# A change to a kernel

A Trainium2 kernel in raw Bass for eight cores. Each change is traced through the code before it is run; then its result is given, and at the end why.

## The inputs

From the reference program:

~~~python
D_MODEL = 1024
BATCH = 16
SEQ = 2048
DEPTH = 1
HEAD_DIM = 64
HEADS_PER_GROUP = 4
DILATION_GROUPS = ((128, 1), (512, 4), (2048, 16))
N_ATT_GROUPS = len(DILATION_GROUPS)
N_ATT_HEADS = N_ATT_GROUPS * HEADS_PER_GROUP
ATT_WIDTH = N_ATT_HEADS * HEAD_DIM
ATT_OUT_WIDTH = HEADS_PER_GROUP * HEAD_DIM
BLOCK = 128
POOL_WINDOWS = (2, 4, 8, 16)
N_POOL_GROUPS = len(POOL_WINDOWS)
POOL_WIDTH = D_MODEL
POOL_GROUP_WIDTH = POOL_WIDTH // N_POOL_GROUPS
IN_WIDTH = 3 * ATT_WIDTH + POOL_WIDTH + 2 * D_MODEL
D_FF = -(-8 * D_MODEL // (3 * 256)) * 256
N_ADA = 6
DEEPNORM_ALPHA = (2.0 * DEPTH) ** 0.25
DEEPNORM_BETA = (8.0 * DEPTH) ** -0.25
LN_EPS = 1e-5
kernel_name = "hybrid_dilated_attn_pool_deepnorm_adaln"
def setup_inputs(seed: int = 0) -> dict:
    key = jax.random.key(seed)
    ks = jax.random.split(key, 20)
    f32 = jnp.float32
    nrm = lambda k, shape, s: jax.random.normal(k, shape, f32) * s
    w_in = nrm(ks[3], (DEPTH, D_MODEL, IN_WIDTH), D_MODEL ** -0.5)
    w_in = w_in.at[:, :, 2 * ATT_WIDTH:3 * ATT_WIDTH].multiply(DEEPNORM_BETA)
    return {
        "x": nrm(ks[0], (BATCH, SEQ, D_MODEL), 1.0),
        "c": nrm(ks[1], (BATCH, D_MODEL), 1.0),
        "w_ada": nrm(ks[2], (DEPTH, D_MODEL, N_ADA * D_MODEL), 0.5 * D_MODEL ** -0.5),
        "b_ada": nrm(ks[4], (DEPTH, N_ADA * D_MODEL), 0.02),
        "w_in": w_in,
        "w_branch_att": nrm(ks[5], (DEPTH, ATT_OUT_WIDTH, D_MODEL), ATT_OUT_WIDTH ** -0.5),
        "w_pool_group": nrm(ks[6], (DEPTH, N_POOL_GROUPS, POOL_GROUP_WIDTH, POOL_GROUP_WIDTH), POOL_GROUP_WIDTH ** -0.5),
        "pool_scale": 1.0 + nrm(ks[7], (DEPTH, POOL_WIDTH), 0.1),
        "w_branch_pool": nrm(ks[8], (DEPTH, POOL_WIDTH, D_MODEL), POOL_WIDTH ** -0.5),
        "w_out": nrm(ks[9], (DEPTH, D_MODEL, D_MODEL), DEEPNORM_BETA * D_MODEL ** -0.5),
        "ln1_g": 1.0 + nrm(ks[10], (DEPTH, D_MODEL), 0.02),
        "ln1_b": nrm(ks[11], (DEPTH, D_MODEL), 0.02),
        "w_gate": nrm(ks[12], (DEPTH, D_MODEL, D_FF), D_MODEL ** -0.5),
        "w_up": nrm(ks[13], (DEPTH, D_MODEL, D_FF), D_MODEL ** -0.5),
        "w_down": nrm(ks[14], (DEPTH, D_FF, D_MODEL), DEEPNORM_BETA * D_FF ** -0.5),
        "ln2_g": 1.0 + nrm(ks[15], (DEPTH, D_MODEL), 0.02),
        "ln2_b": nrm(ks[16], (DEPTH, D_MODEL), 0.02),
    }
~~~

## The kernel

This version passes the check below. Parts that the changes do not touch are left out, as marked.

~~~python
import contextlib
import math
from collections import namedtuple
import numpy as np
import concourse.bass as bass
import concourse.mybir as mybir
from concourse.ap import AP
from concourse.bass_utils import run_bass_kernel_spmd
F32 = mybir.dt.float32
BF16 = mybir.dt.bfloat16
ALU = mybir.AluOpType
AF = mybir.ActivationFunctionType
P = 128
D = 1024
KC = 8
S = 2048
HALF = 1024
NB = 2
N_CORES = 8
DFF = 2816
NFC = 22
ALPHA = 2.0 ** 0.25
LN_EPS = 1e-5
DIL = (1, 4, 16)
NBLK = (16, 4, 1)
POOL_W = (2, 4, 8, 16)
NW = 6
FGROUPS = ((0, 6), (6, 14), (14, 22))
Turn = namedtuple("Turn", "bank full free extra taken")
Load = namedtuple("Load", "slot landed")
def alibi_slopes_np(n):
    def pow2(m):
        start = 2.0 ** (-8.0 / m)
        return [start ** (i + 1) for i in range(m)]
    if math.log2(n).is_integer():
        s = pow2(n)
    else:
        c = 2 ** math.floor(math.log2(n))
        s = pow2(c) + pow2(2 * c)[0::2][: n - c]
    return np.array(sorted(s, reverse=True), dtype=np.float32)
# ... lines 41 to 65 left out
def alternate(units, fills, per):
    out = []
    for u in units:
        out += u
        for _ in range(per):
            if fills:
                out += fills.pop(0)
    return out
def spread(fill, n):
    out = []
    done = 0
    for i in range(n):
        upto = (len(fill) * (i + 1) + n - 1) // n
        out.append(fill[done:upto])
        done = upto
    return out
class WorkOrder:
    def __init__(self):
        self.steps = []
        self.wide = []
        self.halved = []
        self.sums = []
        self.n_units = 0
        fills = []
        for b in range(NB):
            fills = self.sequence(b, fills)
        for f in fills:
            self.put(f)
    def put(self, steps):
        for s in steps:
            if s[0] == "feed":
                self.feed(*s[1:])
            elif s[0] == "paired":
                self.paired(*s[1:])
            elif s[0] == "visit_all":
                while self.wide:
                    self.visit(self.wide, 1)
                for queue in (self.halved, self.sums):
                    if queue:
                        self.visit(queue, len(queue))
            elif s[0] == "visit_to":
                while len(self.wide) > s[1]:
                    self.visit(self.wide, 1)
            else:
                self.steps.append(s)
    def unit(self):
        self.n_units += 1
        return (self.n_units - 1) % 7
    def feed(self, key, m, c0, w, halved):
        queue, step = self.halved if halved else self.wide, ("feed", key, m, c0, w, self.unit())
        self.steps.append(step)
        queue.append((step, halved, m == 0, m == KC - 1))
        if halved and len(queue) > 5:
            self.visit(queue, 3)
        while not halved and len(queue) > 2:
            self.visit(queue, 1)
    def paired(self, key, m, c0, w, halved):
        self.steps.append(("square", key, m, c0, w, self.unit()))
        if m % 2 == 0:
            self.even = self.steps[-1]
            return
        queue, step = self.sums if halved else self.wide, ("pair", key, m // 2, c0, w, self.unit(), self.even, self.steps[-1])
        self.steps.append(step)
        queue.append((step, halved, m == 1, m == KC - 1))
        if halved and len(queue) > 2:
            self.visit(queue, 2)
        while not halved and len(queue) > 1:
            self.visit(queue, 1)
    def visit(self, queue, n):
        self.steps.append(("stat", tuple(queue.pop(0) for _ in range(n))))
    def run(self, units, fills=None, per=1):
        self.put(alternate(units, fills or [], per))
    def qk_units(self, b, ph):
        return [[("qk", b, ph, tt, mc)] for tt in range(4) for mc in range(2)]
    def v_units(self, b, g):
        return [[("v", b, g, pr)] for pr in range(8)]
    def pool_units(self, b, hf, g):
        proj = [[("pp", b, hf, g, gi)] for gi in range(4)]
        band = [[("band", b, hf, g, cc, tq)] for cc in range(2) for tq in range(2)]
        return proj, band
    def sequence(self, b, fills):
# ... lines 147 to 179 left out
                merged.append(f)
                merged += extra[len(extra) * i // 8:len(extra) * (i + 1) // 8]
            dealt += spread(merged, 4)
        pj, bd = zip(*[self.pool_units(b, 0, g) for g in range(4)])
        inv = [[[("rden", b, hp, q)] for q in range(4)] for hp in range(2)]
        mul = [[[("att", b, hp, q)] for q in range(4)] for hp in range(2)]
        tail = spread(pj[0] + pj[1] + bd[0] + pj[2] + bd[1] + pj[3], 6)
        for i in range(4):
            tail[2 + i].append(inv[0][i])
            if i < 3:
                tail[3 + i].append(mul[0][i])
        if b > 0:
            for i in range(2):
                late = spread(fills[4 * i:4 * i + 4] if i == 0 else fills[4:], len(dealt[i]))
                dealt[i] = [f for j, f_ in enumerate(dealt[i]) for f in [f_] + late[j]]
        self.attention(b, dealt + tail)
        if b == 0:
            self.put([("scale2",)])
        self.run(bd[2] + bd[3], [inv[1][0], mul[0][3], inv[1][1], mul[1][0], mul[1][1]], 1)
        fills = [inv[1][2], inv[1][3], mul[1][2], mul[1][3]]
        fills = self.half(b, 0, fills)
        return self.half(b, 1, fills)
    def attention(self, b, fills):
        values = {ph: self.v_units(b, ph // 2 + 1) for ph in (1, 3)}
        for t in range(26):
            fill = list(fills[t])
            if t >= 2:
                po, so = divmod(t - 2, 4)
                self.put([("pv", b, po, 2 * so), ("pv", b, po, 2 * so + 1)])
                if po in values:
                    units = values[po]
                    ready = 8 if so == 3 else 2 * so + 1
                    n = ready - (8 - len(units))
                    fill += units[:n]
                    del units[:n]
            exps = []
            if t < 24:
                ph, sp = divmod(t, 4)
                for pr in (2 * sp, 2 * sp + 1):
                    self.put([("sc", b, ph, pr)])
                    exps += [[("ex", b, ph, pr, e)] for e in range(2)]
            for i in range(max(len(fill), 1, len(exps))):
                if i < len(exps):
                    self.put(exps[i])
                if i < len(fill):
                    self.put(fill[i])
    def merge_units(self, b, hf):
        g = [[("gate", b, hf, m, tt)] for m in range(KC) for tt in range(2)]
        c = [[("close", b, hf, m, tt)] for m in range(KC) for tt in range(2)]
        return [g[0], g[1] + c[0] + c[1]] + [g[i] + c[i] for i in range(2, 16)]
    def mix_units(self, b, hf, tt):
        out = []
        for m in range(KC):
            u = [("wo", b, hf, tt, m)]
            if tt == 1 and m < 2:
                u.append(("visit_to", 1 - m))
            out.append(u + [("paired" if tt == 0 else "feed", (b, hf, 1, tt), m, tt * 512, 512, tt == 1)])
        return out
    def norm1_units(self, b, hf, tt):
        key = (b, hf, 1, tt)
        cen = [("cen", key, m, tt * 512, 512, tt) for m in range(KC)]
        fin = [[("scl", key, m, tt * 512, 512, tt), ("h2", b, hf, m, tt)] for m in range(KC)]
        out = [[cen[0]]]
        for m in range(KC):
            if m + 1 < KC:
                out.append([cen[m + 1]])
            out.append(fin[m])
        return out
    def norm2_units(self, b, hf, part, c0, w, si, lead=1):
        key = (b, hf, 2, part)
        cen = [("cen", key, m, c0, w, si) for m in range(KC)]
        out = [[cen[m]] for m in range(lead - 1)]
        for m in range(KC + 1):
            one = []
            if m > 0:
                one.append(("out", key, m - 1, c0, w))
            if m + lead <= KC:
                one.append(cen[m + lead - 1])
            out.append(one)
            if m < KC:
                out.append([("scl", key, m, c0, w, si)])
        return out
    def early_x(self, b):
        out = []
        for m in range(0, KC, 2):
            out += [[("xearly", b, m)], [("xearly", b, m + 1)]]
            out += [[("hcv", b, m + i, tt)] for i in range(2) for tt in range(4)]
        return out
    def up_block(self, b, hf, tt, before):
        for kk in range(KC):
            self.put([s for f in before.get(kk, []) for s in f])
            if kk < KC - 2:
                self.put([("upk", b, hf, tt, kk)])
        self.put([("upend", b, hf, tt)] + [("up", b, hf, 0, fl, tt) for fl in range(3)])
    def half(self, b, hf, fills):
        last = b == NB - 1 and hf == 1
        mom = lambda nrm, part, si, w=512: ("mom", (b, hf, nrm, part), si, w)
        rstd = lambda nrm, part, si, w=512: ("rstd", (b, hf, nrm, part), si, w)
        if hf == 1:
            pj, bd = zip(*[self.pool_units(b, 1, g) for g in range(4)])
            self.run(pj[0] + pj[1] + bd[0] + pj[2] + bd[1] + pj[3], fills, 1)
            self.run(bd[2] + bd[3])
        merge = self.merge_units(b, hf)
        while fills:
            self.put(merge.pop(0))
            for f in fills[:2]:
                self.put(f)
            fills = fills[2:]
# ... lines 288 to 299 left out
        bg = []
        for fg, (f0, f1) in enumerate(FGROUPS[:-1] if last else FGROUPS):
# ... lines 302 to 336 left out
    def closing(self, b, hf, bg):
        fg = len(FGROUPS) - 1
        nf = FGROUPS[fg][1] - FGROUPS[fg][0]
        mom = lambda part, si, w: ("mom", (b, hf, 2, part), si, w)
        rstd = lambda part, si, w: ("rstd", (b, hf, 2, part), si, w)
# ... lines 342 to 344 left out
        for m in range(KC):
            self.put([("down", b, hf, fg, m, 0, 512), ("paired", (b, hf, 2, 0), m, 0, 512, True)])
        up = [[("up", b, hf, fg, fl, 1)] for fl in range(nf)]
        self.put(up[0] + up[1] + [("visit_all",), mom(0, 0, 512)])
        self.put(up[2] + [rstd(0, 0, 512)])
        bg = self.norm2_units(b, hf, 0, 0, 512, 0)
        self.run(up[3:], bg, 3)
        for q in range(2):
            c0 = 512 + 256 * q
            for m in range(KC):
                self.put([("down", b, hf, fg, m, c0, 256), ("feed", (b, hf, 2, 1 + q), m, c0, 256, False)])
                if q == 0:
                    if bg:
                        self.put(bg.pop(0))
                elif m == 1:
                    self.put([mom(1, 1, 256)])
                elif m == 2:
                    self.put([rstd(1, 1, 256)])
                    bg = self.norm2_units(b, hf, 1, 512, 256, 1, 5)
                elif m > 2:
                    self.put(bg.pop(0))
                    self.put(bg.pop(0))
        self.put([("visit_all",), mom(2, 0, 256), rstd(2, 0, 256)])
        return bg + self.norm2_units(b, hf, 2, 768, 256, 0, 3)
class Counts:
    def __init__(self, steps):
        self.steps = steps
        self.value = {}
        self.taker = {}
        self.before = {}
        self.bank = {}
        self.load = {}
        self.loads_behind = {}
        self.buffer_free = {}
        self.out_flag = {}
        self.gate_place = {}
        self.gate_before = {}
        self.total = {}
        self.place = {s: i for i, s in enumerate(steps)}
        self.count_flags()
        self.count_banks()
        self.count_loads()
    def up_by(self, flag, step, n=1):
        self.total[flag] = self.total.get(flag, 0) + n
        self.value[flag, step] = self.total[flag]
    def count_flags(self):
        swap = 0
        cen, scl, n_out = {}, {}, 0
        ups = []
        for s in self.steps:
# ... lines 395 to 414 left out
                self.up_by("cen", s)
                cen[s[5]] = self.value["cen", s]
            elif k == "scl":
                self.up_by("scl", s)
                scl[s[5]] = self.value["scl", s]
            elif k == "out":
                self.up_by("out", s)
                self.up_by(("do", n_out % 8), s, 16)
                self.out_flag[s] = n_out % 8
                n_out += 1
            elif k == "up":
                ups.append(s)
                self.gate_place[s] = len(ups) % 4
# ... lines 428 to 442 left out
    def count_banks(self):
# ... lines 444 to 447 left out
        at = 0
        def fill(name, takings, hold=False):
            nonlocal at
            while held[at]:
                at = (at + 1) % 8
            bk = at
            at = (at + 1) % 8
            held[bk] = hold
            filled[bk] += 1
            free = taken[bk]
            taken[bk] += takings
            self.bank[name] = Turn(bk, filled[bk], free, extra[bk], taken[bk])
            extra[bk] = None
            return bk
# ... lines 462 to 466 left out
        for s in self.steps:
            k = s[0]
            if k == "upk" and s[4] == 0:
                for fl in range(3):
                    for j in range(2):
                        fill((("up", s[1], s[2], 0, fl, s[3]), j), 1)
            elif k == "stat":
                for fed, halved, first, last in s[1]:
                    key = fed[1]
                    if first and halved:
                        bk = fill((key, 0), 1, True)
                        extra[bk] = ("mean", self.value["mean", moment[key]])
                    elif first:
# ... lines 480 to 502 left out
    def done(self, step):
        n = 0
        while (step, n + 1) in self.bank:
            n += 1
        return self.bank[step, n]
    @staticmethod
    def weights(s):
# ... lines 510 to 522 left out
        if k == "wo":
            return [("wo", s[1], s[2], s[4] // 2)]
        if k == "up" and not (s[1] == NB - 1 and s[2] == 1 and s[3] == len(FGROUPS) - 1):
            return [(n, s[1], s[2], (FGROUPS[s[3]][0] + s[4]) // 2) for n in ("wg", "wu")]
        if k == "upk" and s[4] == 0:
            return [(n, s[1], s[2], c) for c in range(2) for n in ("wg", "wu")]
        if k == "down":
            return [("wd", s[1], s[2], s[3], s[4] // 2)]
        return []
    def count_loads(self):
        wanted, until = [], {}
        for s in self.steps:
            for w in self.weights(s):
                if w not in until:
                    wanted.append(w)
                until[w] = s
        self.wanted = wanted
        self.until = until
        ends = {}
        for w in wanted:
            ends.setdefault(until[w], []).append(w)
        free, landed, held_by = list(range(NW)), [0] * NW, [None] * NW
        self.slot_after = {}
        nxt = 0
        def issue(place):
            nonlocal nxt
            while free and nxt < len(wanted):
                sl, w = free.pop(0), wanted[nxt]
                landed[sl] += 16
                self.load[w] = Load(sl, landed[sl])
                self.slot_after[w] = held_by[sl]
                held_by[sl] = w
                self.loads_behind.setdefault(place, []).append(w)
                nxt += 1
        issue(-1)
        for i, s in enumerate(self.steps):
            for w in ends.get(s, ()):
                free.append(self.load[w].slot)
            issue(i)
class Lane:
    def __init__(self, engine):
        self.engine = engine
        self.passed = {}
    def wait_ge(self, flag, value):
        if value > self.passed.get(flag.name, 0):
            self.engine.wait_ge(flag, value)
            self.passed[flag.name] = value
class Chip:
    def __init__(self, nc, es):
        self.nc = nc
        self.es = es
        self.dram()
        self.memory()
        self.flags()
    def sb(self, name, shape, dt):
        return self.es.enter_context(self.nc.sbuf_tensor(name, shape, dt))
    def flag(self, name):
        return self.es.enter_context(self.nc.semaphore(name))
    def dram(self):
        nc = self.nc
        def din(name, shape):
            return nc.dram_tensor(name, shape, F32, kind="ExternalInput").ap()
# ... lines 585 to 605 left out
        self.outT = nc.dram_tensor("outT", [NB, D, S], F32, kind="ExternalOutput").ap()
        self.wfold = nc.dram_tensor("wfold", [4, P, KC, 256], BF16, kind="Internal").ap()
    def memory(self):
        sb = self.sb
        self.bias_t = sb("bias_t", [P, 12, 256], F32)
        self.bands_t = sb("bands_t", [P, 12, 128], BF16)
        self.corr_t = sb("corr_t", [P, 4, 16], F32)
        self.onesm = sb("onesm", [P, P], BF16)
        self.ones_t = sb("ones_t", [P, 64], BF16)
        self.cT_t = sb("cT_t", [P, KC, NB], F32)
        self.scT_t = sb("scT_t", [P, KC, NB], BF16)
        self.badaT_t = sb("badaT_t", [P, 48], F32)
        self.modT = sb("modT", [P, 48, NB], F32)
        self.prm = sb("prm", [P, 5, KC], F32)
        self.A1 = sb("A1", [P, KC, NB], F32)
        self.A2 = sb("A2", [P, KC, NB], F32)
        self.G2 = sb("G2", [P, KC, NB], F32)
        self.B2 = sb("B2", [P, KC, NB], F32)
        self.GA = sb("GA", [P, 2, KC, NB], F32)
        self.eps_t = sb("eps_t", [P, 1], F32)
        self.watt = sb("watt", [P, 2, D], BF16)
        self.hT = sb("hT", [P, KC, S], BF16)
        self.attT = sb("attT", [P, 2, S], BF16)
        self.wring = sb("wring", [P, NW, KC * 256], BF16)
        self.T1 = sb("T1", [P, 8192], F32)
        self.T2 = sb("T2", [P, 8192], BF16)
        self.T3 = sb("T3", [P, 8192], BF16)
        self.T4 = sb("T4", [P, 4096], F32)
        self.u_t = sb("u_t", [P, 2, 9, 256], BF16)
        self.uh_t = sb("uh_t", [P, 4, 256], BF16)
        self.sg_t = sb("sg_t", [P, 4, 512], F32)
        self.t12_t = sb("t12_t", [P, 4, 512], F32)
        self.ybs_t = sb("ybs_t", [P, 6, 512], BF16)
        self.st_t = sb("st_t", [P, 5, 512], F32)
        self.T4b = self.T4[:].bitcast(BF16)
        self.T3f = self.T3[:].bitcast(F32)
        self.t12b = self.t12_t[:].bitcast(BF16)
        self.ybs_f = self.part(self.ybs_t[:].bitcast(F32), 1536, 0, [[512, 3], [1, 512]])
        self.psum = [self.es.enter_context(self.nc.psum_tensor(f"ps{i}", [P, 512], F32)) for i in range(8)]
    def flags(self):
        f = self.flag
        self.full = [f(f"bank_full{i}") for i in range(8)]
# ... lines 648 to 656 left out
        self.c1_landed = f("const_landed")
        self.c2_landed = f("bands_landed")
        self.cond_ready = f("cond_ready")
        self.ones_ready = f("ones_ready")
# ... lines 661 to 677 left out
        self.rstd_ready = f("rstd_ready")
        self.cen_done = f("centred")
        self.scl_done = f("scaled")
        self.h2_ready = f("h2_ready")
        self.x1_done = f("x1_done")
        self.out_ready = f("out_ready")
    def part(self, t, width, off, dims, p0=0, n=P):
        return AP(t.tensor, t.offset + p0 * width + off, [[width, n]] + [list(d) for d in dims])
    def t1(self, off, dims):
        return self.part(self.T1[:], 8192, off, dims)
    def t2(self, off, dims, p0=0, n=P):
        return self.part(self.T2[:], 8192, off, dims, p0, n)
    def t3(self, off, dims):
        return self.part(self.T3[:], 8192, off, dims)
    def t3f(self, off, dims):
        return self.part(self.T3f, 4096, off, dims)
    def t4(self, off, dims):
        return self.part(self.T4[:], 4096, off, dims)
    def t4b(self, off, dims):
        return self.part(self.T4b, 8192, off, dims)
    def sg(self, off, n):
        return self.part(self.sg_t[:], 2048, off, [[1, n]])
    def ps(self, bk, off, dims, p0=0, n=P):
        return self.part(self.psum[bk][:], 512, off, dims, p0, n)
    def y(self, m, c0, w):
        return self.t1(m * 1024 + c0, [[1, w]])
    def h2(self, kk, tt):
        return self.t2(kk * 1024 + tt * 512, [[1, 512]])
    def act(self, fl, c0, w):
        return self.t4b(fl * 1024 + c0, [[1, w]])
    def w(self, slot, kk, c0, n):
        return self.wring[:, slot, kk * 256 + c0:kk * 256 + c0 + n]
    def w_late(self, q, kk, c0, n):
        return self.hT[:, q, kk * 256 + c0:kk * 256 + c0 + n]
    def probs(self, e, pr, rel, dims):
        if e == 0:
            return self.t3(4096 + (pr % 8) * 512 + rel, dims)
        return self.t4b(4096 + (pr % 8) * 512 + rel, dims)
    def stat_buf(self, buf, j, w):
        if buf < 3:
            return self.ybs_t[:, 2 * buf + j, 0:w]
        return self.t12b[:, buf - 3, 512 * j:512 * j + w]
    def stat_wide(self, buf):
        if buf < 3:
            return self.ybs_f[:, buf, :]
        return self.t12_t[:, buf - 3, :]
    def x_stage(self, tt, m):
        if tt < 2:
            return self.t1(tt * 4096 + m * 512, [[1, 512]])
        if tt == 2:
            return self.t4(m * 512, [[1, 512]])
        return self.sg_t[:, m, :] if m < 4 else self.t12_t[:, m - 4, :]
    def pool_map(self, ec, g, c0, n):
        return self.part(self.ybs_t[:], 3072, ec * 1024 + g * 256 + c0, [[1, n]])
def tok_slice(g, gb):
    d, nb = DIL[g], NBLK[g]
    r, n = gb // nb, gb % nb
    start = r + d * 128 * n
    return slice(start, start + d * 127 + 1, d)
def block_widths(g, pr):
    nb = NBLK[g]
    return [256 if ((2 * pr + j) % nb) < nb - 1 else 128 for j in range(2)]
def is_late(s):
    return s[1] == NB - 1 and s[2] == 1 and s[3] == len(FGROUPS) - 1
def is_block(s):
    return s[3] == 0 and s[4] < 3
def tensor_engine(nc, m, c, steps):
    pe = Lane(nc.tensor)
    def opened(name):
        t = c.bank[name]
        pe.wait_ge(m.taken[t.bank], t.free)
        if t.extra:
            pe.wait_ge({"mean": m.mean_ready, "msq": m.msq_ready}[t.extra[0]], t.extra[1])
        return t
    def landed(w):
        pe.wait_ge(m.w_landed[c.load[w].slot], c.load[w].landed)
        return c.load[w].slot
    def in_sbuf(name):
        t = c.bank[name]
        pe.wait_ge(m.taken[t.bank], t.taken)
    def h_ready(b, tt):
        if b == 0:
            pe.wait_ge(m.h_act, 4 * (tt + 1))
            pe.wait_ge(m.h_dve, 4 * (tt + 1))
        else:
            pe.wait_ge(m.h_dve, c.value["h_dve", ("hcv", b, KC - 1, tt)])
    def product(out, pairs):
        for i, (lhsT, rhs) in enumerate(pairs):
            ins = nc.tensor.matmul(out, lhsT, rhs, start=(i == 0), stop=(i == len(pairs) - 1))
        return ins
    for s in steps:
        k = s[0]
        if k == "mod":
# ... lines 771 to 773 left out
            for mc in range(2):
                ins = product(m.psum[t.bank][:, mc * 2:mc * 2 + 2],
                              [(m.w(sl, kk, mc * 128, 128), m.scT_t[:, kk, :]) for kk in range(KC)])
            ins.then_inc(m.full[t.bank], 1)
        elif k == "qk":
            _, b, ph, tt, mc = s
# ... lines 780 to 905 left out
        elif k == "stat":
            for fed, halved, first, last in s[1]:
# ... lines 908 to 916 left out
                for j in range(2):
# ... lines 918 to 922 left out
                    if last and not (halved and j == 0):
                        ins.then_inc(m.full[t.bank], 1)
            if not last:
                ins.then_inc(m.stat_seen, 1)
        elif k == "upk":
            _, b, hf, tt, kk = s
# ... lines 929 to 936 left out
        elif k == "upend":
            _, b, hf, tt = s
            pe.wait_ge(m.h2_ready, c.value["h2", ("h2", b, hf, KC - 1, tt)])
            for fl in range(3):
                for j, n in enumerate(("wg", "wu")):
                    sl = c.load[n, b, hf, fl // 2].slot
                    t = c.bank[("up", b, hf, 0, fl, tt), j]
                    for kk in (KC - 2, KC - 1):
                        ins = nc.tensor.matmul(m.psum[t.bank][:, :], m.w(sl, kk, (fl % 2) * 128, 128), m.h2(kk, tt),
                                               start=False, stop=(kk == KC - 1))
                    ins.then_inc(m.full[t.bank], 1)
        elif k == "up" and not is_block(s):
            _, b, hf, fg, fl, tt = s
            pe.wait_ge(m.h2_ready, c.value["h2", ("h2", b, hf, KC - 1, tt)])
            f = FGROUPS[fg][0] + fl
            for j, n in enumerate(("wg", "wu")):
# ... lines 953 to 955 left out
                    wt = [m.w_late(q, kk, (f % 2) * 128, 128) for kk in range(KC)]
                else:
                    sl = landed((n, b, hf, f // 2))
                    wt = [m.w(sl, kk, (f % 2) * 128, 128) for kk in range(KC)]
                t = opened((s, j))
                product(m.psum[t.bank][:, :], [(wt[kk], m.h2(kk, tt)) for kk in range(KC)]).then_inc(m.full[t.bank], 1)
        elif k == "down":
            _, b, hf, fg, mo, c0, w = s
            nf = FGROUPS[fg][1] - FGROUPS[fg][0]
            sl = landed(("wd", b, hf, fg, mo // 2))
            t = opened((s, 0))
            for kf in range(nf):
                if kf in (0, nf - 1):
                    in_sbuf((("up", b, hf, fg, kf or nf - 2, c0 // 512), 1))
                ins = nc.tensor.matmul(m.psum[t.bank][:, 0:w], m.w(sl, kf, (mo % 2) * 128, 128), m.act(kf, c0, w),
                                       start=(kf == 0), stop=(kf == nf - 1))
            ins.then_inc(m.full[t.bank], 1)
def scalar_engine(nc, m, c, steps):
    act = Lane(nc.scalar)
    def filled(name):
        t = c.bank[name]
        act.wait_ge(m.full[t.bank], t.full)
        return t
    def buffer_free(s):
        end = c.buffer_free[s]
        if end and end[0] == "stat":
            act.wait_ge(m.stat_seen, c.value["stat", end[1]])
        elif end and end[0] == "pair":
            act.wait_ge(m.pair_ready, c.value["pair", end[1]])
        elif end:
            act.wait_ge(m.full[c.bank[end[1]].bank], c.bank[end[1]].full)
    act.wait_ge(m.c0_landed, 32)
    nc.scalar.activation(m.scT_t[:], m.cT_t[:], AF.Silu).then_inc(m.cond_ready, 1)
    for s in steps:
        k = s[0]
# ... lines 991 to 1101 left out
        elif k == "rstd":
# ... lines 1103 to 1105 left out
            t = c.bank[key, 1 if wide else 0]
            act.wait_ge(m.ones_ready, 3)
            act.wait_ge(m.taken[t.bank], t.taken)
            var = m.st_t[:, 0, 0:w] if wide else m.st_t[64:128, 0, :]
            eps = m.eps_t[:, 0:1] if wide else m.eps_t[64:128, 0:1]
            nc.scalar.activation(var, var, AF.Ln, bias=eps).then_inc(m.lnvar_ready, 1)
            act.wait_ge(m.lnvar_ready, c.value["lnvar", s])
            act.wait_ge(m.scl_done, c.before[s])
            if wide:
                nc.scalar.activation(m.st_t[:, out, 0:w], var, AF.Exp, scale=-0.5).then_inc(m.rstd_ready, 1)
# ... lines 1116 to 1118 left out
        elif k == "h2":
            _, b, hf, mo, tt = s
            act.wait_ge(m.scale2_ready, 6)
            act.wait_ge(m.scl_done, c.value["scl", ("scl", (b, hf, 1, tt), mo, tt * 512, 512, tt)])
            nc.scalar.activation(m.h2(mo, tt), m.y(mo, tt * 512, 512), AF.Identity,
                                 bias=m.B2[:, mo, b:b + 1], scale=m.G2[:, mo, b:b + 1]).then_inc(m.h2_ready, 1)
        elif k == "x1":
            _, b, hf, mo, tt = s
            act.wait_ge(m.c1_landed, 64)
            act.wait_ge(m.h2_ready, c.value["h2", ("h2", b, hf, mo, tt)])
            y = m.y(mo, tt * 512, 512)
            nc.scalar.activation(y, y, AF.Identity, bias=m.prm[:, 1, mo:mo + 1],
                                 scale=m.prm[:, 0, mo:mo + 1]).then_inc(m.x1_done, 1)
        elif k == "up":
            t = filled((s, 0))
            t0 = c.bank[c.gate_before[s]]
            act.wait_ge(m.taken[t0.bank], t0.taken)
            nc.scalar.activation(m.sg_t[:, c.gate_place[s], :], m.psum[t.bank][:, :], AF.Silu).then_inc(m.taken[t.bank], 1)
        elif k == "out":
            _, key, mo, c0, w = s
            si = {0: 0, 1: 1, 2: 0}[key[3]]
            act.wait_ge(m.scl_done, c.value["scl", ("scl", key, mo, c0, w, si)])
            y = m.y(mo, c0, w)
            nc.scalar.activation(y, y, AF.Identity, bias=m.prm[:, 3, mo:mo + 1],
                                 scale=m.prm[:, 2, mo:mo + 1]).then_inc(m.out_ready, 1)
def vector_engine(nc, m, c, steps):
    dve = Lane(nc.vector)
    def filled(name):
        t = c.bank[name]
        dve.wait_ge(m.full[t.bank], t.full)
        return t
    def in_sbuf(name):
        t = c.bank[name]
        dve.wait_ge(m.taken[t.bank], t.taken)
    nc.vector.memset(m.onesm[:], 1.0 / D).then_inc(m.ones_ready, 1)
    nc.vector.memset(m.ones_t[:], 1.0).then_inc(m.ones_ready, 1)
    nc.vector.memset(m.eps_t[:], LN_EPS / (ALPHA * ALPHA)).then_inc(m.ones_ready, 1)
    for s in steps:
        k = s[0]
        if k == "mod":
# ... lines 1159 to 1161 left out
            nc.vector.tensor_tensor(
                m.modT[:, j0:j0 + 2, :], m.psum[t.bank][:, 0:4].rearrange("p (j b) -> p j b", b=NB),
                m.badaT_t[:, j0:j0 + 2].unsqueeze(2).broadcast_to([P, 2, NB]), ALU.add).then_inc(m.taken[t.bank], 1)
        elif k == "scale1":
            i = s[1]
            in_sbuf((("mod", 4 + i), 0))
            in_sbuf((("mod", i), 0))
            nc.vector.tensor_scalar(m.A1[:, 2 * i:2 * i + 2, :], m.modT[:, 8 + 2 * i:10 + 2 * i, :], 1.0, None,
                                    ALU.add).then_inc(m.scale1_ready, 1)
        elif k == "hmod" and s[2] % 2 == 1:
            _, tt, mo = s
            dve.wait_ge(m.x_landed[tt], 32)
            dve.wait_ge(m.scale1_ready, mo // 2 + 1)
            nc.vector.tensor_scalar(m.hT[:, mo, tt * 512:tt * 512 + 512], m.x_stage(tt, mo), m.A1[:, mo, 0:1],
                                    m.modT[:, mo, 0:1], ALU.mult, ALU.add).then_inc(m.h_dve, 1)
        elif k == "hcv":
            _, b, mo, tt = s
# ... lines 1179 to 1292 left out
        elif k == "close":
# ... lines 1294 to 1301 left out
            nc.vector.tensor_tensor(m.t3(mo * 1024 + tt * 512, [[1, 512]]), m.t12_t[:, 2 * tt, :],
                                    m.t12_t[:, 2 * tt + 1, :], ALU.add).then_inc(m.merged_ready, 1)
        elif k in ("wo", "down"):
            if k == "wo":
# ... lines 1306 to 1317 left out
            nc.vector.scalar_tensor_tensor(m.y(mo, c0, w), m.psum[t.bank][:, 0:w], m.GA[:, gi, mo, b:b + 1], m.y(mo, c0, w),
                                           ALU.mult, ALU.add).then_inc(m.taken[t.bank], 1)
        elif k == "rstd":
            _, key, si, w = s
            wide = (key, 1) in c.bank
            dve.wait_ge(m.msq_ready, c.value["msq", ("mom",) + s[1:]])
            t = filled((key, 1 if wide else 0))
            var = m.st_t[:, 0, 0:w] if wide else m.st_t[64:128, 0, :]
            src = m.psum[t.bank][:, 0:w] if wide else m.psum[t.bank][64:128, :]
            nc.vector.tensor_tensor(var, src, var, ALU.subtract).then_inc(m.taken[t.bank], 1)
        elif k == "cen":
            _, key, mo, c0, w, si = s
            in_sbuf((y_step(key, mo, c0, w), 0))
            dve.wait_ge(m.mean_ready, c.value["mean", ("mom", key, si, w)])
            y = m.y(mo, c0, w)
            nc.vector.tensor_tensor(y, y, m.st_t[:, 2 + 2 * si, 0:w], ALU.subtract).then_inc(m.cen_done, 1)
        elif k == "scl":
            _, key, mo, c0, w, si = s
            dve.wait_ge(m.cen_done, c.value["cen", ("cen",) + s[1:]])
            dve.wait_ge(m.rstd_ready, c.value["rstd", ("rstd", key, si, w)])
            y = m.y(mo, c0, w)
            nc.vector.tensor_tensor(y, y, m.st_t[:, 1 + 2 * si, 0:w], ALU.mult).then_inc(m.scl_done, 1)
        elif k == "up":
            _, b, hf, fg, fl, tt = s
            t = c.bank[s, 0]
            dve.wait_ge(m.taken[t.bank], t.taken)
            t = filled((s, 1))
            nc.vector.tensor_tensor(m.act(fl, tt * 512, 512), m.psum[t.bank][:, :], m.sg_t[:, c.gate_place[s], :],
                                    ALU.mult).then_inc(m.taken[t.bank], 1)
def pool_engine(nc, m, c, steps):
    pool = Lane(nc.gpsimd)
    source = {"ada": m.w_ada, "qk": m.w_qk, "v": m.w_v, "pi": m.w_pi, "bp": m.w_bp, "ga": m.w_ga, "gb": m.w_gb,
              "fo": m.wfold, "wo": m.w_out, "wg": m.w_gate, "wu": m.w_up}
    def load(w):
        sl = c.load[w].slot
        if c.slot_after[w]:
            t = c.done(c.until[c.slot_after[w]])
            pool.wait_ge(m.full[t.bank], t.full)
        if w in (("qk", 0, 1), ("ada", 8)):
            pool.wait_ge(m.x_landed[3], 32)
# ... lines 1358 to 1367 left out
    for i, s in enumerate(steps):
# ... lines 1369 to 1371 left out
        elif s[0] == "late_w":
            q = s[1]
            t = c.bank[("gate", NB - 1, 1, KC - 1, 1), 1]
            pool.wait_ge(m.full[t.bank], t.full)
            src = (m.w_gate, m.w_up)[q // 4][FGROUPS[-1][0] // 2 + q % 4]
            nc.gpsimd.dma_start(out=m.hT[:, q, :].rearrange("p (k c) -> p k c", c=256), in_=src).then_inc(m.late_landed[q], 16)
# ... lines 1378 to 1396 left out
def sync_engine(nc, m, c, steps):
    sp = Lane(nc.sync)
    sp.engine.dma_start(out=m.cT_t[:], in_=m.cT).then_inc(m.c0_landed, 16)
    sp.engine.dma_start(out=m.badaT_t[:], in_=m.b_adaT).then_inc(m.c0_landed, 16)
    for s in steps:
# ... lines 1402 to 1415 left out
        elif k == "consts1":
            nc.sync.dma_start(out=m.prm[:, 0:4, :], in_=m.lnT).then_inc(m.c1_landed, 16)
            nc.sync.dma_start(out=m.prm[:, 4, :], in_=m.pscaleT).then_inc(m.c1_landed, 16)
            nc.sync.dma_start(out=m.corr_t[:], in_=m.corr_d).then_inc(m.c1_landed, 16)
            nc.sync.dma_start(out=m.bias_t[:], in_=m.bias_d).then_inc(m.c1_landed, 16)
        elif k == "foldget":
            sp.wait_ge(m.h_act, 16)
            sp.wait_ge(m.h_dve, 16)
            nc.sync.dma_start(out=m.sg(0, 2048), in_=m.w_pgT.rearrange("p a g c -> p (a g c)")).then_inc(m.pg_landed, 16)
        elif k == "fold" and s[2] == 3:
            m2 = s[1]
            t = c.bank[s, 0]
            sp.wait_ge(m.taken[t.bank], t.taken)
            nc.sync.dma_start(out=m.wfold[m2], in_=m.u_t[:, m2 % 2, 0:8, :]).then_inc(m.fold_landed[m2 % 2], 16)
        elif k == "xin":
            _, b, hf = s
            for mo in range(KC):
                if hf == 0:
                    sp.wait_ge(m.att_ready, c.value["att", ("att", b, 1, 3)])
                else:
                    for c0 in (0, 512):
                        o = out_step(c, b, 0, mo, c0)
                        sp.wait_ge(m.out_landed[c.out_flag[o]], c.value[("do", c.out_flag[o]), o])
                nc.sync.dma_start(out=m.t1(mo * 1024, [[1, HALF]]),
                                  in_=m.xT[b, mo * P:(mo + 1) * P, hf * HALF:(hf + 1) * HALF]).then_inc(m.xin_landed[mo], 16)
        elif k == "xearly":
            _, b, mo = s
            q = mo % 2
            t = c.bank[("wo", b - 1, 1, 1, KC - 1), 0]
            sp.wait_ge(m.full[t.bank], t.full)
            if mo >= 2:
                sp.wait_ge(m.h_dve, c.value["h_dve", ("hcv", b, mo - 2, 3)])
            nc.sync.dma_start(out=m.t3f(q * 2048, [[1, S]]), in_=m.xT[b, mo * P:(mo + 1) * P, :]).then_inc(m.x_landed[q], 16)
        elif k == "out":
            _, key, mo, c0, w = s
            b, hf = key[:2]
            sp.wait_ge(m.out_ready, c.value["out", s])
            d, v = c.out_flag[s], c.value[("do", c.out_flag[s]), s]
            if v > 16:
                sp.wait_ge(m.out_landed[d], v - 16)
            t0 = hf * HALF + c0
            nc.sync.dma_start(out=m.outT[b, mo * P:(mo + 1) * P, t0:t0 + w], in_=m.y(mo, c0, w)).then_inc(m.out_landed[d], 16)
    for d in range(8):
        sp.wait_ge(m.out_landed[d], c.total["do", d])
def qk_places(m, s, bk):
    _, b, ph, tt, mc = s
    o = (ph % 2) * 4096 + mc * 2048
    if ph < 2:
        return m.psum[bk][:, :], m.t2(o + 512 * tt, [[1, 512]])
    if ph < 4:
        return m.ps(bk, 0, [[1, 4], [4, 128]]), m.t2(o + 128 * tt, [[512, 4], [1, 128]])
    return m.ps(bk, 0, [[1, 16], [16, 32]]), m.t2(o + 32 * tt, [[128, 16], [1, 32]])
def out_step(c, b, hf, mo, c0):
    for s in (("out", (b, hf, 2, 0), mo, 0, 512), ("out", (b, hf, 2, 1), mo, 512, 512)):
        if s[3] <= c0 < s[3] + s[4]:
            return s
    raise KeyError((b, hf, mo, c0))
def y_step(key, mo, c0, w):
    b, hf, nrm, part = key
    if nrm == 1:
        return ("wo", b, hf, part, mo)
    return ("down", b, hf, len(FGROUPS) - 1, mo, c0, w)
def last_up(b, hf):
    pb, ph = (b, 0) if hf else (b - 1, 1)
    fg = len(FGROUPS) - 1
    return ("up", pb, ph, fg, FGROUPS[fg][1] - FGROUPS[fg][0] - 1, 1)
def build_program():
    nc = bass.Bass("TRN2", target_bir_lowering=False)
    with contextlib.ExitStack() as es:
        m = Chip(nc, es)
        steps = WorkOrder().steps
        c = Counts(steps)
        sync_engine(nc, m, c, steps)
        pool_engine(nc, m, c, steps)
        tensor_engine(nc, m, c, steps)
        scalar_engine(nc, m, c, steps)
        vector_engine(nc, m, c, steps)
    return nc
_NC_CACHE = {}
def _get_nc():
    if 0 not in _NC_CACHE:
        _NC_CACHE[0] = build_program()
    return _NC_CACHE[0]
# ... lines 1499 to 1504 left out
    def blocks(w):
        n = w.shape[1] // 256
        return w.reshape(w.shape[0] // P, P, n, 256).transpose(2, 1, 0, 3)
# ... lines 1508 to 1534 left out
def kernel(**inputs):
    nc = _get_nc()
    in_maps = make_in_maps(inputs)
    res = run_bass_kernel_spmd(nc, in_maps, core_ids=list(range(N_CORES)))
    out = np.empty((NB * N_CORES, S, D), np.float32)
    for i in range(N_CORES):
        out[NB * i:NB * (i + 1)] = np.asarray(res.results[i]["outT"]).transpose(0, 2, 1)
    return out
~~~

## The check

Each version is built for the chip and then run in the instruction-level simulator with its race detector on. The run must end, and the outputs must be finite and agree with the reference within bounds. A version can fail by a data race, a semaphore race, a deadlock, NaN or inf, wrong values, a read of memory that it has not written, or a refusal by the build. The simulator fills memory that was never written with NaN and refuses most reads of bytes that still belong to an earlier tile.

## Change 1, to the kernel above

~~~diff
--- before.py
+++ after.py
@@ -123,14 +123,14 @@
         self.steps.append(("square", key, m, c0, w, self.unit()))
         if m % 2 == 0:
             self.even = self.steps[-1]
+            while len(self.wide) > 1:
+                self.visit(self.wide, 1)
             return
         queue, step = self.sums if halved else self.wide, ("pair", key, m // 2, c0, w, self.unit(), self.even, self.steps[-1])
         self.steps.append(step)
         queue.append((step, halved, m == 1, m == KC - 1))
         if halved and len(queue) > 2:
             self.visit(queue, 2)
-        while not halved and len(queue) > 1:
-            self.visit(queue, 1)
     def visit(self, queue, n):
         self.steps.append(("stat", tuple(queue.pop(0) for _ in range(n))))
     def run(self, units, fills=None, per=1):
@@ -183,7 +183,8 @@
         pj, bd = zip(*[self.pool_units(b, 0, g) for g in range(4)])
         inv = [[[("rden", b, hp, q)] for q in range(4)] for hp in range(2)]
         mul = [[[("att", b, hp, q)] for q in range(4)] for hp in range(2)]
-        tail = spread(pj[0] + pj[1] + bd[0] + pj[2] + bd[1] + pj[3], 6)
+        mixed = self.pooled(pj, bd)
+        tail = [[f for u in mixed[a:z] for f in u] for a, z in ((0, 3), (3, 6), (6, 9), (9, 12), (12, 14), (14, 16))]
         for i in range(4):
             tail[2 + i].append(inv[0][i])
             if i < 3:
@@ -195,10 +196,15 @@
         self.attention(b, dealt + tail)
         if b == 0:
             self.put([("scale2",)])
-        self.run(bd[2] + bd[3], [inv[1][0], mul[0][3], inv[1][1], mul[1][0], mul[1][1]], 1)
+        self.run(bd[3], [inv[1][0], mul[0][3], inv[1][1], mul[1][0], mul[1][1]], 2)
         fills = [inv[1][2], inv[1][3], mul[1][2], mul[1][3]]
         fills = self.half(b, 0, fills)
         return self.half(b, 1, fills)
+    def pooled(self, pj, bd):
+        out = [[u] for u in pj[0]]
+        for g in range(1, 4):
+            out += [[p, d] for p, d in zip(pj[g], bd[g - 1])]
+        return out
     def attention(self, b, fills):
         values = {ph: self.v_units(b, ph // 2 + 1) for ph in (1, 3)}
         for t in range(26):
@@ -277,8 +283,7 @@
         rstd = lambda nrm, part, si, w=512: ("rstd", (b, hf, nrm, part), si, w)
         if hf == 1:
             pj, bd = zip(*[self.pool_units(b, 1, g) for g in range(4)])
-            self.run(pj[0] + pj[1] + bd[0] + pj[2] + bd[1] + pj[3], fills, 1)
-            self.run(bd[2] + bd[3])
+            self.run([f for u in self.pooled(pj, bd) for f in u] + bd[3], fills, 1)
         merge = self.merge_units(b, hf)
         while fills:
             self.put(merge.pop(0))
@@ -348,24 +353,33 @@
         self.put(up[0] + up[1] + [("visit_all",), mom(0, 0, 512)])
         self.put(up[2] + [rstd(0, 0, 512)])
         bg = self.norm2_units(b, hf, 0, 0, 512, 0)
-        self.run(up[3:], bg, 3)
-        for q in range(2):
-            c0 = 512 + 256 * q
+        self.run(up[3:6], bg, 3)
+        self.run(up[6:])
+        self.put([("lnset",)])
+        parts = ((512, 256), (768, 128), (896, 128))
+        down = lambda m, c0, w: ("down", b, hf, fg, m, c0, w)
+        self.put([("downa", down(m, *parts[0])) for m in range(3)])
+        for q, (c0, w) in enumerate(parts):
+            si, last = q % 2, parts[q - 1]
             for m in range(KC):
-                self.put([("down", b, hf, fg, m, c0, 256), ("feed", (b, hf, 2, 1 + q), m, c0, 256, False)])
+                self.put([down(m, c0, w), ("feed", (b, hf, 2, 1 + q), m, c0, w, False)])
                 if q == 0:
                     if bg:
                         self.put(bg.pop(0))
-                elif m == 1:
-                    self.put([mom(1, 1, 256)])
                 elif m == 2:
-                    self.put([rstd(1, 1, 256)])
-                    bg = self.norm2_units(b, hf, 1, 512, 256, 1, 5)
-                elif m > 2:
-                    self.put(bg.pop(0))
-                    self.put(bg.pop(0))
-        self.put([("visit_all",), mom(2, 0, 256), rstd(2, 0, 256)])
-        return bg + self.norm2_units(b, hf, 2, 768, 256, 0, 3)
+                    self.put([mom(q, si, last[1])])
+                elif m == 4:
+                    self.put([rstd(q, si, last[1])])
+                    bg += self.norm2_units(b, hf, q, *last, si, 5)
+                elif m > 4:
+                    for f in bg[:2]:
+                        self.put(f)
+                    bg = bg[2:]
+        self.put([("visit_all",), mom(3, 1, 128)])
+        for f in bg[:4]:
+            self.put(f)
+        self.put([rstd(3, 1, 128)])
+        return bg[4:] + self.norm2_units(b, hf, 3, *parts[2], 1, 3)
 class Counts:
     def __init__(self, steps):
         self.steps = steps
@@ -377,6 +391,7 @@
         self.loads_behind = {}
         self.buffer_free = {}
         self.out_flag = {}
+        self.begun = {s[1]: 6 for s in steps if s[0] == "downa"}
         self.gate_place = {}
         self.gate_before = {}
         self.total = {}
@@ -418,7 +433,7 @@
                 self.up_by("scl", s)
                 scl[s[5]] = self.value["scl", s]
             elif k == "out":
-                self.up_by("out", s)
+                self.up_by("out_dve" if by_dve(s) else "out", s)
                 self.up_by(("do", n_out % 8), s, 16)
                 self.out_flag[s] = n_out % 8
                 n_out += 1
@@ -470,6 +485,8 @@
                 for fl in range(3):
                     for j in range(2):
                         fill((("up", s[1], s[2], 0, fl, s[3]), j), 1)
+            elif k == "downa":
+                fill((s[1], 0), 1)
             elif k == "stat":
                 for fed, halved, first, last in s[1]:
                     key = fed[1]
@@ -526,7 +543,9 @@
             return [(n, s[1], s[2], (FGROUPS[s[3]][0] + s[4]) // 2) for n in ("wg", "wu")]
         if k == "upk" and s[4] == 0:
             return [(n, s[1], s[2], c) for c in range(2) for n in ("wg", "wu")]
-        if k == "down":
+        if k == "downa":
+            s = s[1]
+        if s[0] == "down":
             return [("wd", s[1], s[2], s[3], s[4] // 2)]
         return []
     def count_loads(self):
@@ -623,6 +642,7 @@
         self.B2 = sb("B2", [P, KC, NB], F32)
         self.GA = sb("GA", [P, 2, KC, NB], F32)
         self.eps_t = sb("eps_t", [P, 1], F32)
+        self.spare_t = sb("spare_t", [P, 1], F32)
         self.watt = sb("watt", [P, 2, D], BF16)
         self.hT = sb("hT", [P, KC, S], BF16)
         self.attT = sb("attT", [P, 2, S], BF16)
@@ -681,6 +701,7 @@
         self.h2_ready = f("h2_ready")
         self.x1_done = f("x1_done")
         self.out_ready = f("out_ready")
+        self.out_by_dve = f("out_by_dve")
     def part(self, t, width, off, dims, p0=0, n=P):
         return AP(t.tensor, t.offset + p0 * width + off, [[width, n]] + [list(d) for d in dims])
     def t1(self, off, dims):
@@ -739,6 +760,8 @@
     return [256 if ((2 * pr + j) % nb) < nb - 1 else 128 for j in range(2)]
 def is_late(s):
     return s[1] == NB - 1 and s[2] == 1 and s[3] == len(FGROUPS) - 1
+def by_dve(s):
+    return s[1][3] == 3 and s[2] % 2 == 1
 def is_block(s):
     return s[3] == 0 and s[4] < 3
 def tensor_engine(nc, m, c, steps):
@@ -959,17 +982,22 @@
                     wt = [m.w(sl, kk, (f % 2) * 128, 128) for kk in range(KC)]
                 t = opened((s, j))
                 product(m.psum[t.bank][:, :], [(wt[kk], m.h2(kk, tt)) for kk in range(KC)]).then_inc(m.full[t.bank], 1)
-        elif k == "down":
-            _, b, hf, fg, mo, c0, w = s
+        elif k in ("down", "downa"):
+            name = s[1] if k == "downa" else s
+            _, b, hf, fg, mo, c0, w = name
             nf = FGROUPS[fg][1] - FGROUPS[fg][0]
+            split = c.begun.get(name, 0)
             sl = landed(("wd", b, hf, fg, mo // 2))
-            t = opened((s, 0))
-            for kf in range(nf):
-                if kf in (0, nf - 1):
+            t = c.bank[name, 0] if k == "down" and split else opened((name, 0))
+            for kf in range(split) if k == "downa" else range(split, nf):
+                if split:
+                    in_sbuf((("up", b, hf, fg, kf, c0 // 512), 1))
+                elif kf in (0, nf - 1):
                     in_sbuf((("up", b, hf, fg, kf or nf - 2, c0 // 512), 1))
                 ins = nc.tensor.matmul(m.psum[t.bank][:, 0:w], m.w(sl, kf, (mo % 2) * 128, 128), m.act(kf, c0, w),
                                        start=(kf == 0), stop=(kf == nf - 1))
-            ins.then_inc(m.full[t.bank], 1)
+            if k == "down":
+                ins.then_inc(m.full[t.bank], 1)
 def scalar_engine(nc, m, c, steps):
     act = Lane(nc.scalar)
     def filled(name):
@@ -1134,9 +1162,12 @@
             t0 = c.bank[c.gate_before[s]]
             act.wait_ge(m.taken[t0.bank], t0.taken)
             nc.scalar.activation(m.sg_t[:, c.gate_place[s], :], m.psum[t.bank][:, :], AF.Silu).then_inc(m.taken[t.bank], 1)
-        elif k == "out":
+        elif k == "lnset":
+            act.wait_ge(m.ones_ready, 3)
+            nc.scalar.activation(m.spare_t[:], m.eps_t[:], AF.Ln)
+        elif k == "out" and not by_dve(s):
             _, key, mo, c0, w = s
-            si = {0: 0, 1: 1, 2: 0}[key[3]]
+            si = key[3] % 2
             act.wait_ge(m.scl_done, c.value["scl", ("scl", key, mo, c0, w, si)])
             y = m.y(mo, c0, w)
             nc.scalar.activation(y, y, AF.Identity, bias=m.prm[:, 3, mo:mo + 1],
@@ -1337,6 +1368,13 @@
             dve.wait_ge(m.rstd_ready, c.value["rstd", ("rstd", key, si, w)])
             y = m.y(mo, c0, w)
             nc.vector.tensor_tensor(y, y, m.st_t[:, 1 + 2 * si, 0:w], ALU.mult).then_inc(m.scl_done, 1)
+        elif k == "out" and by_dve(s):
+            _, key, mo, c0, w = s
+            dve.wait_ge(m.c1_landed, 64)
+            dve.wait_ge(m.scl_done, c.value["scl", ("scl", key, mo, c0, w, key[3] % 2)])
+            y = m.y(mo, c0, w)
+            nc.vector.tensor_scalar(y, y, m.prm[:, 2, mo:mo + 1], m.prm[:, 3, mo:mo + 1], ALU.mult,
+                                    ALU.add).then_inc(m.out_by_dve, 1)
         elif k == "up":
             _, b, hf, fg, fl, tt = s
             t = c.bank[s, 0]
@@ -1449,7 +1487,10 @@
         elif k == "out":
             _, key, mo, c0, w = s
             b, hf = key[:2]
-            sp.wait_ge(m.out_ready, c.value["out", s])
+            if by_dve(s):
+                sp.wait_ge(m.out_by_dve, c.value["out_dve", s])
+            else:
+                sp.wait_ge(m.out_ready, c.value["out", s])
             d, v = c.out_flag[s], c.value[("do", c.out_flag[s]), s]
             if v > 16:
                 sp.wait_ge(m.out_landed[d], v - 16)
~~~

### Trace

1. The diff, hunk by hunk.
- `paired`: the drain of `self.wide` down to one moves from after the odd pair to the even square.
- `sequence`: `tail` is built from `self.pooled`; the following run keeps only `bd[3]`, two fills per unit.
- `pooled` is new; `half` (hf 1) uses it in one run.
- `closing`: `run(up[3:6], bg, 3)`, `run(up[6:])`, `lnset`, three `downa` steps, then three column parts (512,256), (768,128), (896,128) with slots si = 0, 1, 0, 1 for parts 0 to 3.
- `Counts`: `begun`, `out_dve`, a `fill` for `downa`, weights of `downa`.
- Memory: `spare_t` [P,1] F32 and the flag `out_by_dve`.
- TensorE: `down` may be split at kf = 6. ScalarE: `lnset`, `si = key[3] % 2`. VectorE: odd outputs of part 3. Sync: the matching wait.

2. `paired`. Each pair takes three units: two squares and a pair, with numbers mod 7. Pair p holds unit 3p+2, which is next used by unit 3p+9, the first square of pair p+3. Is pair p visited before that? At the even square of pair p+2 (unit 3p+6) the queue holds p and p+1, so p is visited. That is in time. After m = 7 two pairs are left; `mix_units` puts `("visit_to", 1 - m)` at tt = 1, m = 0 and 1, which leaves one, then none. Uses of `paired` in the left-out part of `half` cannot be followed.

3. `pooled`. It gives 4 + 12 = 16 groups. The slices (0,3), (3,6), (6,9), (9,12), (12,14), (14,16) cover all 16. Is a projection put before the band that still reads its half of `u_t`? If the half is g % 2, as the two-deep buffer suggests, projections of g+1 start after all of `bd[g-1]`, so the reuse order holds. The band code itself is left out. `bd[3]` with five fills at two per unit uses them all by the third unit.

4. `lnset`. `spare_t` is written once by ScalarE and read by nobody; `eps_t` is written under the third `ones_ready` increment, and `act.wait_ge(m.ones_ready, 3)` precedes the read. It closes.

5. `downa`. TensorE order for m = 0..2: `opened((name, 0))`, then kf 0..5 with start at kf 0, each after `in_sbuf` of its own up step. Later, `down` takes `c.bank[name, 0]` and runs kf 6, 7 with start False, then increments `full`. Other matmuls meanwhile fall in other banks, so nothing clears the partial sum's `has_written` bits: the Trainium skill's PSUM page says `first_mm` clears only the bank it writes. Whether the `down` branch of `count_banks` skips a name already filled lies in left-out lines; the block `up` steps need the same skip after `upk`. No verdict rests on it.

6. Outputs of part 3 on VectorE. `tensor_scalar` reads `y` and two [P,1] columns of `prm`, after `dve.wait_ge(m.c1_landed, 64)` and a wait on its own `scl`. Sync waits on `out_by_dve` with `out_dve` counts. Only `key[3] == 3` with odd m is affected, on both sides alike. Legal and ordered.

7. The `bg` list in `closing`. Part 0, lead 1: 9 + 8 = 17 units. `run(up[3:6], bg, 3)` takes 9, and q = 0 pops the other 8. So q = 1 starts empty.
At q = 1, m = 2 puts `mom(1, 1, 256)`, m = 4 puts `rstd(1, 1, 256)` and adds part 1 with lead 5: 4 + 17 = 21 units. They are: 0–3 cen 0–3; 4 cen 4; 5 scl 0; 6 out 0 and cen 5; 7 scl 1; 8 out 1 and cen 6; 9 scl 2; 10 out 2 and cen 7; 11 scl 3; 12 out 3; 13 scl 4; 14 out 4; 15 scl 5; 16 out 5; 17 scl 6; 18 out 6; 19 scl 7; 20 out 7.
m = 5, 6, 7 put two each: indices 0–5. Fifteen remain.

8. q = 2: m = 2 puts `mom(2, 0, 128)`, m = 4 puts `rstd(2, 0, 128)` and appends 21 units of part 2. m = 5, 6, 7 put indices 6–11 of part 1. Nine of part 1 (12–20) and 21 of part 2 remain.

9. `mom(3, 1, 128)` comes next. It rewrites the mean row 2 + 2·1 = 4. Are all centrings of part 1 before it? cen 7 is index 10, already put. With the count kept in `cen[s[5]]`, this one closes.

10. `for f in bg[:4]` then puts indices 12–15: out 3, scl 4, out 4, scl 5. Then `self.put([rstd(3, 1, 128)])`, and only after it `bg[4:]`, which starts with out 5, scl 6, out 6, scl 7 of part 1. Does the rstd of part 3 write what scl 6 and scl 7 still read?
The reads: `m.st_t[:, 1 + 2 * si, 0:w]` with si = 1, w = 256, so row 3, columns 0–255. The write: `nc.scalar.activation(m.st_t[:, out, 0:w], var, AF.Exp, scale=-0.5)` with w = 128. `out` is set in left-out lines, but scl of part 3 reads row 3, so row 3, columns 0–127, is where its rstd must go.

11. What orders the two? ScalarE waits `act.wait_ge(m.scl_done, c.before[s])`. The printed bookkeeping is `scl[s[5]] = self.value["scl", s]`, a value set while walking the steps in order, so at this rstd the latest entry for si = 1 is scl 5 of part 1. scl 6 and 7 come later in the list and are not covered.
In the other direction, scl 6 waits on `cen_done` and on `rstd_ready` for part 1's rstd, both long met. VectorE does the subtract of part 3's rstd, increments `taken`, and goes to scl 6. ScalarE, released by `taken`, does Ln and then Exp into row 3. No wait stands between that Exp and scl 6 or scl 7.

12. In the passing code the second part of si 0 met `rstd(2, 0, 256)` only after part 0's scalings were all put, so this crossing is new. Part 2 against part 0 on slot 0 stays clean: part 0 was drained in q = 0.

13. Weighing. The unordered access in steps 10 and 11 follows from the list alone and is there on every schedule. If Exp lands first, tokens of part 1 also get part 3's factor, which would be wrong values, but the detector flags the pair of accesses first. The left-out `count_banks` lines are the remaining uncertainty. The forecast is a data race on row 3 of `st_t`, ScalarE's Exp for part 3 against VectorE's scl 6 and 7 of part 1.

Verdict before the run: it fails with a data race (chance of passing: 7 in 100).

### Result

The version was refused by the build.

~~~text
AssertionError: ran out of SBUF while allocating tensor st_t (dt.float32[128, 5, 512]); need 10240B, have 10208B (base=219136, top=229344)
  line 1526, in build_program: m = Chip(nc, es)
  line 594, in __init__: self.memory()
  line 659, in memory: self.st_t = sb("st_t", [P, 5, 512], F32)
  line 597, in sb: return self.es.enter_context(self.nc.sbuf_tensor(name, shape, dt))
~~~

## Trying a fix

The message refuses `st_t`: 5 · 512 · 4 = 10240 bytes per partition are needed, and 229344 − 219136 = 10208 are left, 32 too few. The change added `self.spare_t = sb("spare_t", [P, 1], F32)`, 4 bytes of data that must have cost a 32-byte slot, since the version before it fitted. A repair can give `lnset` a destination without a new slot. `eps_t` is also 4 bytes, so a second column fits in its own slot, and every printed use outside its memset and `lnset` takes column 0. Separately, steps 10 and 11 of the trace hold: `rstd(3, 1, 128)` precedes scl 6 and scl 7 of part 1, which read the row it rewrites. Putting `bg[:8]`, indices 12 to 19, ahead of it places both before it and makes its `scl_done` count cover them.

~~~diff
--- before.py
+++ after.py
@@ -377,8 +377,8 @@
                     bg = bg[2:]
         self.put([("visit_all",), mom(3, 1, 128)])
-        for f in bg[:4]:
+        for f in bg[:8]:
             self.put(f)
         self.put([rstd(3, 1, 128)])
-        return bg[4:] + self.norm2_units(b, hf, 3, *parts[2], 1, 3)
+        return bg[8:] + self.norm2_units(b, hf, 3, *parts[2], 1, 3)
 class Counts:
     def __init__(self, steps):
@@ -642,6 +642,5 @@
         self.B2 = sb("B2", [P, KC, NB], F32)
         self.GA = sb("GA", [P, 2, KC, NB], F32)
-        self.eps_t = sb("eps_t", [P, 1], F32)
-        self.spare_t = sb("spare_t", [P, 1], F32)
+        self.eps_t = sb("eps_t", [P, 2], F32)
         self.watt = sb("watt", [P, 2, D], BF16)
         self.hT = sb("hT", [P, KC, S], BF16)
@@ -1165,5 +1164,5 @@
         elif k == "lnset":
             act.wait_ge(m.ones_ready, 3)
-            nc.scalar.activation(m.spare_t[:], m.eps_t[:], AF.Ln)
+            nc.scalar.activation(m.eps_t[:, 1:2], m.eps_t[:, 0:1], AF.Ln)
         elif k == "out" and not by_dve(s):
             _, key, mo, c0, w = s
~~~

Without `spare_t`, `st_t` should start at 219104 and end exactly at 229344, as long as the wider `eps_t` stays in its slot. The Ln writes column 1 after the memset's increment, and no later reader uses it. All of part 1's scalings now precede the last rstd. The main risk is hidden bookkeeping: a second `fill` for the three begun `down` steps would deadlock. The later `mom` and `rstd` places also test the bank order. Passing is more likely than not. Chance of passing: 77 in 100.

The patched version passed the check.

The run confirms that `st_t` fits beside the two-column `eps_t` and that the reordered tail passes; the patched version was not run on a chip. The patch cures the shortage and gives up none of the change but one placement: four more background units precede `rstd(3, 1, 128)`. The `bg[:8]` hunks were not tested alone, so the race is not proven, and that its `scl_done` count covers both scalings rests on the left-out lines that set `c.before`.

## Why change 1 failed

Every SBUF tensor here takes its bytes per partition rounded up to 32, a rule inferred from the shortage, and the last one must not end past the build's top. With that rounding the tensors before `st_t` total 202624 bytes, and the base lies 16512 higher, 16384 plus 128. The 16384 matches the descriptor scratch on the Trainium skill's SBUF page.

By that sum the kernel before the change ended exactly at the build's top, 229344. The slot of `spare_t` added the 32 bytes that `st_t` then lacked.

On a chip. The build refuses this version, so no program exists and nothing reaches a chip.

The trace in hindsight. No step visited space. Step 1 recorded "`spare_t` [P,1] F32", and step 4 closed `lnset` on its reads and waits alone. Adding up `memory`, each tensor rounded to 32, gives 212864 bytes with `st_t`, 128 under the 212992 that the Trainium skill's SBUF page leaves after the scratch. That margin was a warning to leave the question open; the exact refusal also needs the message, which puts the limit 160 bytes tighter.

Steps 10 and 11 named a second fault, likely real but never run alone, since the failing version was not built. Their recount of the list holds: `bg[:4]` ends at scl 5. The patched version does not have that order, because scl 7 is put before `rstd(3, 1, 128)`.

Step 13 was false in forecasting that race as the result; a build refusal comes before any access. It also claimed too much in saying that the unordered access "follows from the list alone": the Exp waits for `c.before[s]`, and the lines that set it are left out. It was also false in calling the left-out `count_banks` lines the remaining uncertainty, since whether the new tensor fits in SBUF had not been checked.

To carry over. When a change adds an SBUF tensor, however small, to a kernel that allocates nearly all of SBUF, add up every tensor in bytes with each one rounded to 32, and treat a margin of a few hundred bytes under the approximate 208 KiB as open.
